# A change to a kernel

A Trainium2 kernel in Tile for eight cores. Each change is traced through the code before it is run; then its result is given, and at the end why.

## The inputs

From the reference program:

~~~python
D_MODEL = 1024
BATCH = 1
SEQ = 512
DEPTH = 2
ROPE_THETA = 10000.0
NORM_EPS = 1e-6
Q_BLOCK = 128
NEG_INF = -1e30
N_BRANCHES = 3
DIFF_HEADS = 4
DIFF_HEAD_DIM = 64
DIFF_V_DIM = 2 * DIFF_HEAD_DIM
DIFF_WIDTH = DIFF_HEADS * DIFF_V_DIM
DIL_PATTERNS = ((128, 1), (512, 4), (2048, 16))
DIL_HEADS = 4
DIL_HEAD_DIM = 64
DIL_WIDTH = DIL_HEADS * DIL_HEAD_DIM
MLA_HEADS = 8
MLA_NOPE_DIM = 64
MLA_ROPE_DIM = 32
MLA_V_DIM = 64
MLA_Q_LORA = 768
MLA_KV_LORA = 256
MLA_WIDTH = MLA_HEADS * MLA_V_DIM
MLP_HIDDEN = 4 * D_MODEL
IN_COLS = (2 * DIFF_HEADS * 2 * DIFF_HEAD_DIM + DIFF_WIDTH
           + len(DIL_PATTERNS) * 3 * DIL_HEADS * DIL_HEAD_DIM
           + MLA_Q_LORA + MLA_KV_LORA + MLA_ROPE_DIM
           + N_BRANCHES * D_MODEL)
kernel_name = "hybrid_gated_diff_dilated_mla_encoder"
_drawn_inputs = setup_float32
def setup_float32(seed: int = 0) -> dict:
    key = jax.random.key(0)
    ks = jax.random.split(key, 20)
    def nrm(k, shape, fan_in):
        return jax.random.normal(k, shape, jnp.float32) * (fan_in ** -0.5)
    def gain(k, shape):
        return 1.0 + 0.05 * jax.random.normal(k, shape, jnp.float32)
    return {
        "x": jax.random.normal(ks[0], (BATCH, SEQ, D_MODEL), jnp.float32),
        "w_in": nrm(ks[1], (DEPTH, D_MODEL, IN_COLS), D_MODEL),
        "b_gate": 0.01 * jax.random.normal(ks[2], (DEPTH, N_BRANCHES, D_MODEL), jnp.float32),
        "g_mix": gain(ks[3], (DEPTH, D_MODEL)),
        "diff_lambda": 0.1 * jax.random.normal(ks[4], (DEPTH, 4, DIFF_HEAD_DIM), jnp.float32),
        "g_diff": gain(ks[5], (DEPTH, DIFF_V_DIM)),
        "g_cq": gain(ks[6], (DEPTH, MLA_Q_LORA)),
        "g_ckv": gain(ks[7], (DEPTH, MLA_KV_LORA)),
        "w_uq": nrm(ks[8], (DEPTH, MLA_Q_LORA, MLA_HEADS * (MLA_NOPE_DIM + MLA_ROPE_DIM)), MLA_Q_LORA),
        "w_ukv": nrm(ks[9], (DEPTH, MLA_KV_LORA, MLA_HEADS * (MLA_NOPE_DIM + MLA_V_DIM)), MLA_KV_LORA),
        "w_o_diff": nrm(ks[10], (DEPTH, DIFF_WIDTH, D_MODEL), DIFF_WIDTH),
        "w_o_dil": nrm(ks[11], (DEPTH, DIL_WIDTH, D_MODEL), DIL_WIDTH),
        "w_o_mla": nrm(ks[12], (DEPTH, MLA_WIDTH, D_MODEL), MLA_WIDTH),
        "w_out": nrm(ks[13], (DEPTH, D_MODEL, D_MODEL), D_MODEL),
        "g_mlp": gain(ks[14], (DEPTH, D_MODEL)),
        "w_up": nrm(ks[15], (DEPTH, D_MODEL, MLP_HIDDEN), D_MODEL),
        "w_down": nrm(ks[16], (DEPTH, MLP_HIDDEN, D_MODEL), MLP_HIDDEN),
        "g_final": gain(ks[17], (D_MODEL,)),
    }
def setup_float32(seed=0):
    import zlib
    import numpy as np
    out = dict(_drawn_inputs(seed))
    spreads = {}
    factors = {'b_gate': 8.0, 'g_cq': 8.0, 'g_ckv': 8.0}
    for name, (base, spread) in spreads.items():
        noise = np.random.default_rng([zlib.crc32(name.encode()), seed]).standard_normal(out[name].shape)
        drawn = base * np.exp(spread * noise) if base else spread * noise
        out[name] = jnp.asarray(drawn.astype(out[name].dtype))
    for name, factor in factors.items():
        out[name] = (out[name] * factor).astype(out[name].dtype)
    return out
def setup_inputs():
    return {k: jnp.asarray(v).astype(jnp.bfloat16) for k, v in setup_float32(0).items()}
~~~

## The kernel

This version passes the check below. Parts that the changes do not touch are left out, as marked.

~~~python
import math
import ml_dtypes
import numpy as np
import concourse.bass as bass
from concourse import mybir
BF = mybir.dt.bfloat16
F32 = mybir.dt.float32
FH = mybir.dt.float16
I32 = mybir.dt.int32
ALU = mybir.AluOpType
AF = mybir.ActivationFunctionType
AX = mybir.AxisListType
G = [list(range(8))]
RANKS = ("core_a", "core_b", "hbm")
NEG = -1e30
# ... lines 16 to 22 stand in the diff
def _tables():
    pos_n = np.array([64 * (q // 64) + 4 * (q % 16) + (q % 64) // 16 for q in range(512)])
    inv64 = 10000.0 ** (-np.arange(32) / 32.0)
    inv32 = 10000.0 ** (-np.arange(16) / 16.0)
    f64 = np.tile(inv64, 4)
    t = {}
    a = f64[:, None] * pos_n[None, :]
    t["ropen"] = np.stack([np.cos(a), np.sin(a)], 1).astype(np.float16)
    own = np.array([[4 * n + 2 * hf + c for c in range(2) for n in range(128)] for hf in range(2)])
    a = f64[None, :, None] * own[:, None, :]
    t["ropeo"] = np.stack([np.cos(a), np.sin(a)], 2).astype(np.float16)
    t["ropeq"] = (0.125 * np.stack([np.cos(a), np.sin(a)], 2)).astype(np.float16)
    ident = np.eye(128)
    t["idh"] = ident.astype(np.float16)
    t["idb"] = ident.astype(ml_dtypes.bfloat16)
# ... lines 38 to 60 left out
    sc = 96.0 ** -0.5
    t["ropem"] = np.stack([np.cos(a), np.sin(a) * sgn[None, :, None]], 2).astype(np.float32)
    a = f32_[:, None] * pos_n[None, :]
    t["ropemq"] = (sc * np.stack([np.cos(a), np.sin(a) * sgn[:, None]], 1)).astype(np.float32)
    return t
def kernel(tc, ins, outs):
    nc = tc.nc
    out = outs[0]
    pid = nc.sync.partition_id()
    half = pid % 2
    hd64 = (pid // 2) * 64
    hd128 = (pid // 2) * 128
    pe_half = nc.tensor.partition_id() % 2
    OWN = nc.tensor.snap(pe_half * 32)
# ... lines 75 to 77 left out
    tabs = {k: nc.inline_tensor(v, name="tab_" + k) for k, v in _tables().items()}
    with (
        tc.sbuf_pool(name="cst", bufs=1) as cp,
        tc.sbuf_pool(name="wts", bufs=1) as wp,
        tc.sbuf_pool(name="act", bufs=1) as ap,
        tc.psum_pool(name="ps", bufs=1) as psp,
        tc.manual_schedule(engines={mybir.EngineType.SP, mybir.EngineType.PE}),
    ):
        BANKS = {"pj": 2, "rp": 1, "sc": 2, "tp": 2, "o": 1}
        def ps(tag, dt=F32):
# ... lines 88 to 109 stand in the diff
            return t
        onesb = cp.tile([128, 128], BF, name="onesb")
        nc.vector.memset(onesb[:], 1.0)
        onesf = cp.tile([128, 128], F32, name="onesf")
        nc.vector.memset(onesf[:], 1.0)
        onec = cp.tile([128, 1], BF, name="onec")
# ... lines 116 to 121 stand in the diff
            nc.gpsimd.tensor_copy(corner, dep["ap"])
        def dma(dst, src):
            nc.sync.dma_start(out=dst, in_=src)
        def ld(t, src, n):
            step = t.shape[1] // n
            for i in range(n):
                dma(t[:, i * step:(i + 1) * step], src[:, i * step:(i + 1) * step])
            return t
        def loader(l):
            w = W[l] = {}
            w_in = ins["w_in"][l].rearrange("(k p) n -> p k n", p=128)
            def l_wc():
                t = w["wc"] = wp.tile([128, 8, 128], BF, name="wc")
                dma(t[:], w_in[:, :, bass.ds(3840 + pid * 128, 128)])
                t = w["wkr"] = wp.tile([128, 8, 64], BF, name="wkr")
                dma(t[:, :, 0:32], w_in[:, :, 4864:4896])
            def l_wd():
                wd = wp.tile([128, 3, 8, 128], BF, name="wd")
                for i in (1, 0, 2):
                    for k in (0, 4):
                        dma(wd[:, i, k:k + 4], w_in[:, k:k + 4, bass.ds(512 * i + hd128, 128)])
                w["wd"] = wd
            def l_wl():
                t = wp.tile([128, 4608], BF, name="wl")
                if l == 1:
                    after(t[0:1, 0:1])
                wl = t[:].rearrange("p (k a d) -> p k a d", k=8, a=9)
                for i, (g, t) in enumerate([(0, 0), (1, 0), (2, 0), (1, 1), (2, 1), (2, 2), (0, 1), (0, 2), (1, 2)]):
                    dma(wl[:, :, i], w_in[:, :, bass.ds(1536 + g * 768 + t * 256 + hd64, 64)])
                w["wl"] = wl
            def l_wuq():
                t = w["wuq"] = wp.tile([128, 6, 128], BF, name="wuq")
                dma(t[:, :, 0:96], ins["w_uq"][l].rearrange("(k p) n -> p k n", p=128)[:, :, bass.ds(pid * 96, 96)])
                t = w["wkv"] = wp.tile([128, 2, 128], BF, name="wkv")
                dma(t[:], ins["w_ukv"][l].rearrange("(k p) n -> p k n", p=128)[:, :, bass.ds(pid * 128, 128)])
            def l_wg():
                wg = wp.tile([128, 3, 8, 128], BF, name="wg")
                for i in range(3):
                    for k in (0, 4):
                        dma(wg[:, i, k:k + 4], w_in[:, k:k + 4, bass.ds(4896 + 1024 * i + pid * 128, 128)])
                w["wg"] = wg
            def l_wo():
                for nm, key, n in (("woa", "w_o_diff", 4), ("wob", "w_o_dil", 2), ("woc", "w_o_mla", 4)):
                    t = wp.tile([128, n, 1024], BF, name=nm)
                    w[nm] = ld(t[:], ins[key][l].rearrange("(k p) n -> p k n", p=128), n)
            fs = dict(wc=l_wc, wd=l_wd, wuq=l_wuq, wl=l_wl, wg=l_wg, wo=l_wo, second=lambda: load_second(l))
# ... lines 168 to 170 left out
            return go
        def load_second(l):
            w = W[l]
            t = wp.tile([128, 8, 1024], BF, name="wout", tag="wA")
            w["wout"] = ld(t[:], ins["w_out"][l].rearrange("(k p) n -> p k n", p=128), 8)
            t = wp.tile([128, 4096], BF, name="wup")
            w["wup"] = ld(t[:].rearrange("p (k n) -> p k n", k=8), ins["w_up"][l].rearrange("(k p) n -> p k n", p=128), 4)
            t = wp.tile([128, 4096], BF, name="wdn")
            w["wdn"] = ld(t[:].rearrange("p (k n) -> p k n", k=4), ins["w_down"][l].rearrange("(k p) n -> p k n", p=128), 4)
# ... lines 180 to 193 stand in the diff
            ropek0 = cT["ropek0"] = cp.tile([64, 2, 512], FH, name="ropek0")
            dma(ropek0[:, :, 0:256], tabs["ropeo"][bass.ds(half, 1), 0:64].rearrange("o p a n -> p (o a) n"))
            dma(ropek0[:, :, 256:512], tabs["ropeo"][bass.ds(1 - half, 1), 0:64].rearrange("o p a n -> p (o a) n"))
            ropeqk = cT["ropeqk"] = cp.tile([128, 2, 256], FH, name="ropeqk")
            dma(ropeqk[0:64], tabs["ropeq"][bass.ds(half, 1), 0:64].rearrange("o p a n -> p (o a) n"))
            dma(ropeqk[64:128], tabs["ropeo"][bass.ds(half, 1), 64:128].rearrange("o p a n -> p (o a) n"))
        def load_masks():
            mask0 = cT["mask0"] = cp.tile([128, 2, 512], BF, name="mask0_c")
# ... lines 202 to 208 stand in the diff
        g0 = cp.tile([128, 16], F32, name="g0")
        gv = cp.tile([128, 40], F32, name="gv")
        def first_vector():
            gp = ps("rp", BF)
            nc.tensor.transpose(gp[:, 0:16], vec0[:], idb[0:16, 0:16])
            nc.vector.tensor_copy(g0[:], gp[:, 0:16])
        def other_vectors():
            gp = ps("rp", BF)
            nc.tensor.transpose(gp[:, 0:40], vec[:], idb[0:40, 0:40])
            nc.vector.tensor_copy(gv[:], gp[:, 0:40])
        hb = cp.tile([128, 6], F32, name="hb")
        nlam = cp.tile([128, 2], F32, name="nlam")
        gdf = cp.tile([128, 2], F32, name="gdf")
        def late_vectors():
            gp2 = ps("rp", BF)
            nc.tensor.transpose(gp2[:, 0:8], vec2[0:8, :], idb[0:8, 0:8])
            nc.vector.tensor_scalar(hb[:], gp2[:, 2:8], 0.5, None, op0=ALU.mult)
            lprod = cp.tile([128, 2, 2, 64], F32, name="lprod")
            lsum = cp.tile([128, 2, 2], F32, name="lsum")
            for l in range(2):
                li = 0.8 - 0.6 * math.exp(-0.3 * l)
                nc.vector.tensor_scalar(gdf[:, l:l + 1], gp2[:, l:l + 1], 1.0 - li, None, op0=ALU.mult)
                nc.gpsimd.tensor_tensor(lprod[:, l], lamr[:, l, 0::2, :], lamr[:, l, 1::2, :], op=ALU.mult)
            nc.vector.reduce_sum(lsum[:], lprod[:], axis=AX.X)
            lexp = cp.tile([128, 2, 2], F32, name="lexp")
            nc.scalar.activation(lexp[:].rearrange("p a b -> p (a b)"), lsum[:].rearrange("p a b -> p (a b)"), AF.Exp)
            for l in range(2):
                li = 0.8 - 0.6 * math.exp(-0.3 * l)
                nc.vector.scalar_tensor_tensor(
                    nlam[:, l:l + 1], lexp[:, l, 1:2], -li, lexp[:, l, 0:1], op0=ALU.add, op1=ALU.subtract
# ... lines 239 to 243 left out
        def rsqrt(a, shape, nm):
            y = ap.tile(shape, F32, name="rs_y", tag="rs_y" + nm)
            t = ap.tile(shape, F32, name="rs_t", tag="rs_t" + nm)
            nc.vector.tensor_scalar(
                y[:].bitcast(I32), a.bitcast(I32), -0.5, MAGIC, op0=ALU.mult, op1=ALU.add
            )
            for _ in range(2):
                nc.vector.tensor_tensor(t[:], y[:], y[:], op=ALU.mult)
                nc.vector.scalar_tensor_tensor(t[:], t[:], -0.5, a, op0=ALU.mult, op1=ALU.mult)
                nc.vector.scalar_tensor_tensor(y[:], t[:], 1.5, y[:], op0=ALU.add, op1=ALU.mult)
            return y
        def ag_tiles(t_="ag"):
            return [ap.tile([128, 8, 128], FH, name=t_, tag=f"{t_}{q}") for q in range(4)]
        def ag_send(cc, tiles, src, q, s0=0):
            return cc.remote_dma_broadcast_einops(
                tiles[q][:], src[:, 2 * q:2 * q + 2, :].rearrange("p b n -> p (b n)"),
                remote_sem=cc.sems[s0 + q], repeat="R p f -> S p R f")
        def alltoall(dst, src, stream):
            with tc.collective(replica_groups=G, shared_outs=[dst], sems=1, stream=stream) as cc:
                inc = cc.remote_dma_broadcast_einops(dst, src, remote_sem=cc.sems[0], rearrange="R p S f -> S p R f")
                cc.wait_inc(cc.sems[0], inc, acquire=[dst])
        def hview(tiles, k):
            return tiles[k // 2][:, :, (k % 2) * 64:(k % 2) * 64 + 64]
        def hcls(tiles, k, off):
            b = (k % 2) * 64
            return tiles[k // 2][:, :, bass.ds(off + b, 32)].rearrange("p r (c j) -> p c r j", c=2)
        def clear(p_):
            nc.tensor.matmul(p_, onesb[:, 0:p_.shape[0]], zz[:, 0:p_.shape[1]], start=True, stop=False)
        b2 = cp.tile([128, 256], FH, name="b2")
        k2 = cp.tile([128, 256], FH, name="k2")
        k1 = cp.tile([128, 256], FH, name="k1")
        k0 = cp.tile([128, 512], FH, name="k0")
        nc.gpsimd.memset(k0[64:128, :], 0.0)
        nc.gpsimd.memset(b2[64:128, :], 0.0)
        nc.gpsimd.memset(k2[64:128, :], 0.0)
# ... lines 279 to 288 stand in the diff
        R = slice(64, 96)
        class Pre:
            def __init__(self, x, gcol, lo):
                self.x, self.gcol, self.lo = x, gcol, lo
                self.hi = ap.tile([128, 8, 64], FH, name="hi", tag="hsend")
                if lo:
                    self.lw = ap.tile([128, 8, 64], FH, name="lw", tag="lo")
                    self.sq = ap.tile([128, 8, 64], F32, name="sqf", tag="fd")
                else:
                    self.sq = ap.tile([128, 8, 64], BF, name="sq", tag="sq")
                self.sp = ps("o")
                self.rsn = ap.tile([128, 8, 64], F32, name="rsn")
            def part(self, b0, b1):
                bs = slice(b0, b1)
                g = bc(g0[:, self.gcol + b0:self.gcol + b1], 64)
                nc.vector.tensor_tensor(self.hi[:, bs], self.x[:, bs], g, op=ALU.mult)
                nc.scalar.activation(self.sq[:, bs], self.x[:, bs], AF.Square)
                if self.lo:
                    for b in range(b0, b1):
                        nc.vector.scalar_tensor_tensor(self.lw[:, b], self.x[:, b], g0[:, self.gcol + b:self.gcol + b + 1],
                                                       self.hi[:, b], op0=ALU.mult, op1=ALU.subtract)
            def sums(self, b0, b1):
# ... lines 311 to 321 stand in the diff
                for q in range(2):
                    bs = slice(4 * q, 4 * q + 4)
                    nc.gpsimd.tensor_tensor(h[:, bs], self.hi[:, bs], bcm(self.rs[:], 4), op=ALU.mult)
                hn = [ap.tile([128, 8, 128], FH, name="agn", tag=f"agn{q}") for q in range(4)]
                with tc.collective(replica_groups=G, shared_outs=[t[:] for t in hn], sems=4, stream="hn") as cc:
                    for q in range(4):
                        inc = ag_send(cc, hn, h, q)
                    for q in range(4):
                        cc.wait_inc(cc.sems[q], inc, acquire=[hn[q][:]])
                rso = ap.tile([128, 2, 8, 16], F32, name="rso")
                nc.scalar.activation(rso[:], self.rsn[:, :, bass.ds(AOWN, 32)].rearrange("p r (c j) -> p c r j", c=2), AF.Copy)
                return hn, self.rsn[:].rearrange("p r n -> p (r n)"), rso[:].rearrange("p c r j -> p (c r j)")
# ... lines 334 to 347 stand in the diff
            alltoall(crecv[:], csend[:], "c")
            for i in range(n):
                nc.tensor.matmul(krp[64:128, 0:64], wkr[:, i % 8], terms[i // 8][:, i % 8], start=(i == 0), stop=(i == n - 1))
            rs = pre.rs
            kt1 = ap.tile([128, 64], F32, name="kt1")
            kt2 = ap.tile([128, 64], F32, name="kt2")
            nc.vector.tensor_tensor(kt1[R], krp[R, 0:64], ropem[R, 0], op=ALU.mult)
            nc.vector.tensor_tensor(kt2[R], krp[96:128, 0:64], ropem[R, 1], op=ALU.mult)
            kr = ap.tile([128, 64], F32, name="kr")
            nc.vector.tensor_tensor(kr[R], kt1[R], kt2[R], op=ALU.add)
            krs = ap.tile([32, 2, 64], FH, name="krs")
            if pre.lo:
                nc.vector.tensor_tensor(kr[R], kr[R], rs[R], op=ALU.mult)
                nc.vector.tensor_copy(krs[:, 0], kr[R])
                krh = ap.tile([128, 64], F32, name="krh")
                nc.vector.tensor_copy(krh[R], krs[:, 0])
                nc.vector.tensor_tensor(krs[:, 1], kr[R], krh[R], op=ALU.subtract)
            else:
                nc.vector.tensor_tensor(krs[:, 0], kr[R], rs[R], op=ALU.mult)
            return crecv, krs
        def mla_norm(l, crecv, krs, ms):
            prec = l == 0
            c3 = crecv[:]
            csq = ap.tile([128, 8, 64], F32 if prec else BF, name="csq", tag="fd" if prec else "sq")
            nc.scalar.activation(csq[:], c3, AF.Square)
            cg = ap.tile([128, 8, 64], F32, name="cg", tag="fa")
            nc.vector.tensor_tensor(cg[:], c3, bc(gv[:, 24 + 8 * l:32 + 8 * l], 64), op=ALU.mult)
            sp = ps("o")
# ... lines 376 to 381 left out
            nc.vector.tensor_scalar(em[:], ms[:], 1e-6, None, op0=ALU.mult)
            mc = ap.tile([128, 2, 64], F32, name="msc")
            nc.vector.scalar_tensor_tensor(mc[:, 0], sp[:, 0:64], 1.0 / 768, em[:], op0=ALU.mult, op1=ALU.add)
            nc.vector.scalar_tensor_tensor(mc[:, 1], sp[:, 64:128], 1.0 / 256, em[:], op0=ALU.mult, op1=ALU.add)
            rs = rsqrt(mc[:], [128, 2, 64], "c")
            ch = ap.tile([128, 8, 64], FH, name="ch", tag="ch")
            tgt = ap.tile([128, 8, 64], F32, name="cf", tag="fb") if prec else ch
            nc.vector.tensor_tensor(tgt[:, 6:8], cg[:, 6:8], bcm(rs[:, 1], 2), op=ALU.mult)
            nc.vector.tensor_tensor(tgt[:, 0:6], cg[:, 0:6], bcm(rs[:, 0], 6), op=ALU.mult)
            terms, tiles = [ch], [ag_tiles()]
            if prec:
                cl = ap.tile([128, 8, 64], FH, name="cl", tag="lo")
                nc.scalar.activation(ch[:], tgt[:], AF.Copy)
                nc.vector.tensor_tensor(cl[:], tgt[:], ch[:], op=ALU.subtract)
                terms.append(cl)
                tiles.append(ag_tiles("al"))
            nr = 64 * len(terms)
            krr = ap.tile([32, 8, 128], FH, name="krr")
            krv = krr[:].rearrange("p r f -> p (r f)")[:, 0:8 * nr].rearrange("p (r f) -> p r f", r=8)
            flat = [t for ts in tiles for t in ts]
            with tc.collective(replica_groups=G, shared_outs=[t[:] for t in flat] + [krv], sems=len(flat) + 1, stream="m") as cc:
                for i, tt in enumerate(terms):
                    for q in (3, 0, 1, 2):
                        inc = ag_send(cc, tiles[i], tt, q, 4 * i)
                cc.remote_dma_broadcast_einops(krv, krs[:].rearrange("p a n -> p (a n)")[:, 0:nr],
                                               remote_sem=cc.sems[len(flat)], repeat="R p f -> S p R f")
                for i, t in enumerate(flat):
                    cc.wait_inc(cc.sems[i], inc, acquire=[t[:]])
                cc.wait_inc(cc.sems[len(flat)], inc, acquire=[krv])
            return tiles, krv
        def mla_qkv(l, tiles, krv):
            w = W[l]
            prec = l == 0
            wuq = w["wuq"]
            nc.gpsimd.tensor_copy(wuq[:, :, 96:112], wuq[:, :, 80:96])
            nc.gpsimd.tensor_copy(wuq[:, :, 112:128], wuq[:, :, 64:80])
# ... lines 418 to 421 left out
            for i in range(nt):
                nc.gpsimd.tensor_copy(kc[R, i].rearrange("p (r n) -> p r n", r=8), krv[:, :, i * 64:(i + 1) * 64])
            kvp = ps("pj")
            for i in range(2 * nt):
                nc.tensor.matmul(kvp[:], w["wkv"][:, i % 2], hview(tiles[i // 2], 6 + i % 2), start=(i == 0), stop=(i == 2 * nt - 1))
            nc.scalar.activation(kc[0:64, 0], kvp[0:64], AF.Copy)
            nc.scalar.activation(mvx[64:128], kvp[64:128], AF.Copy)
            if prec:
                nc.vector.tensor_tensor(kc[0:64, 1], kvp[0:64], kc[0:64, 0], op=ALU.subtract)
            qp = ps("pj")
            for i in range(6 * nt):
                nc.tensor.matmul(qp[:], wuq[:, i % 6], hview(tiles[i // 6], i % 6), start=(i == 0), stop=(i == 6 * nt - 1))
            sc = 96.0 ** -0.5
# ... lines 435 to 441 left out
            if prec:
                qf = ap.tile([128, 512], F32, name="qf", tag="fb")
                nc.vector.tensor_tensor(qf[R], qt1[R], qt2[R], op=ALU.add)
                nc.scalar.activation(mq[R, 0], qf[R], AF.Copy)
                nc.vector.tensor_tensor(mq[R, 1], qf[R], mq[R, 0], op=ALU.subtract)
            else:
                nc.vector.tensor_tensor(mq[R, 0], qt1[R], qt2[R], op=ALU.add)
            return mq, kc, mvx
        def scaled(pp, nt, rsv):
            xs = ap.tile([128, 512], FH, name="rp_x", bufs=5)
            nc.vector.tensor_tensor(xs[:, 0:nt], pp[:, 0:nt], rsv, op=ALU.mult)
            return xs
        def plain(pp, nt):
            xs = ap.tile([128, 512], FH, name="rp_x", bufs=5)
            nc.scalar.activation(xs[:, 0:nt], pp[:, 0:nt], AF.Copy)
            return xs
# ... lines 458 to 461 left out
            nc.vector.tensor_tensor(t2[0:np_, 0:nt], xs[0:np_, 0:nt], stab, op=ALU.mult)
            return t1, t2
        def rot(t12, nt, outs_, np_=128):
            t1, t2 = t12
            rp = ps("rp")
            nc.tensor.matmul(rp[0:np_, 0:nt], cT["idh"][0:np_, 0:np_], t1[0:np_, 0:nt], start=True, stop=False)
            nc.tensor.matmul(rp[0:np_, 0:nt], cT["perm"][0:np_, 0:np_], t2[0:np_, 0:nt], start=False, stop=True)
            for dst, rows in outs_:
                nc.scalar.activation(dst, rp[rows, 0:nt], AF.Copy)
# ... lines 471 to 477 stand in the diff
            os4 = osend[:].rearrange("p s (a c j) -> p s a c j", a=2, c=2)
            def proj(cols, rhs_fn, n, m=128, tag="pj"):
                p_ = ps(tag)
                for k in range(8):
                    nc.tensor.matmul(p_[0:m, 0:n], cols(k), rhs_fn(k), start=(k == 0), stop=(k == 7))
                return p_
            def pair(i):
                return lambda k: wl[:, k, i:i + 2, :].rearrange("p a d -> p (a d)")
            own = lambda k: hcls(hn, k, OWN)
            oth = lambda k: hcls(hn, k, OTH)
# ... lines 488 to 495 left out
            mT = ap.tile([128, 4, 4, 128], FH, name="mT", tag="mT")
# ... lines 497 to 537 left out
            def transposed(pbs, dgs, kts, dst, eng):
                tp = ps("tp")
# ... lines 540 to 544 left out
                src = tp[:, 0:n * 128].rearrange("p (a b) -> p a b", a=n)
# ... lines 546 to 557 left out
            def s_diff(qt):
                for sub in range(2):
                    rows = slice(64 * sub, 64 * sub + 64)
                    sp = ps("sc")
# ... lines 562 to 580 left out
                nc.vector.tensor_scalar(msd[:], st["ss"][:], 1.0 / 128, 1e-6, op0=ALU.mult, op1=ALU.add)
# ... lines 582 to 585 left out
                tpd = ps("tp", FH)
# ... lines 587 to 593 left out
                s0, s1 = ps("sc"), ps("sc")
# ... lines 595 to 616 left out
            def vt_mla():
                vt = ps("rp", FH)
                for kt in range(4):
                    nc.tensor.transpose(vt[:, kt * 64:(kt + 1) * 64], mvx[64:128, kt * 128:(kt + 1) * 128],
                                        idh[64:128, 64:128])
                mv = st["mv"] = ap.tile([128, 4, 64], FH, name="mv")
                nc.vector.tensor_copy(mv[:].rearrange("p a b -> p (a b)"), vt[:, 0:256])
            def s_mla(qt):
                sp = ps("sc")
# ... lines 626 to 631 left out
            def t_mla(qt):
                pb, ls = st["M", qt]
                transposed([pb], [diag(ls)], range(4), mT[:, :, qt, :], "AVAV"[qt])
            def v_mla(qt):
                if qt == 0:
                    st["om"] = ps("o")
                om = st["om"]
                qs = slice(qt * 128, (qt + 1) * 128)
                for kt in range(4):
                    nc.tensor.matmul(om[0:64, qs], st["mv"][:, kt], mT[:, kt, qt, :], start=(kt == 0), stop=(kt == 3))
                dst = omsend[:, 2 * qt:2 * qt + 2, :].rearrange("p a b -> p (a b)")
                if qt % 2:
                    nc.vector.tensor_copy(dst, om[0:64, qs])
                else:
                    nc.scalar.activation(dst, om[0:64, qs], AF.Copy)
            def gate_proj(i):
# ... lines 648 to 661 stand in the diff
            rot(t_dk, 512, [(dk[:], slice(0, 128))])
            rot(t_dq, 256, [(dq[:], slice(0, 128))])
            vps = ps("tp", FH)
            for kt in range(4):
                nc.tensor.transpose(vps[:, kt * 128:(kt + 1) * 128], vx[:, kt * 128:(kt + 1) * 128], idh[:])
            nc.scalar.activation(dv[:].rearrange("p a b -> p (a b)"), vps[:, 0:512], AF.Copy)
            t_b1 = pre_rot(x_b1, 256, ropeq[:, 0], ropeq[:, 1])
            pp = proj(pair(2), own, 256)
            x_b2 = plain(pp, 256)
            t_b2 = pre_rot(x_b2, 256, ropeqk[:, 0], ropeqk[:, 1])
            mtiles, krv = mla_norm(l, crecv, krs, ms)
            pp = proj(pair(4), own, 256)
            x2v = plain(pp, 256)
# ... lines 675 to 677 left out
            pp = ps("pj")
            for i, fn in enumerate((own, oth)):
                for k in range(8):
                    nc.tensor.matmul(pp[:, i * 256:(i + 1) * 256], pair(6)(k), fn(k), start=(k == 0), stop=(k == 7))
            x0v = plain(pp, 512)
# ... lines 683 to 686 left out
            pp = proj(lambda k: wl[:, k, 8], own, 256, m=64)
            x1v = ap.tile([64, 256], FH, name="x1v")
            nc.scalar.activation(x1v[:], pp[0:64, 0:256], AF.Copy)
# ... lines 690 to 692 left out
            vp, vp1 = ps("tp", FH), ps("tp", FH)
            for i in range(8):
                if i < 4:
                    src, rows = x0v[64:128, i * 128:(i + 1) * 128], slice(64, 128)
                elif i < 6:
                    src, rows = x1v[:, (i - 4) * 128:(i - 3) * 128], slice(0, 64)
                else:
                    src, rows = x2v[64:128, (i - 6) * 128:(i - 5) * 128], slice(64, 128)
# ... lines 701 to 738 left out
            y0, y1 = ps("sc"), ps("sc")
# ... lines 740 to 753 left out
            y2 = ps("pj")
# ... lines 755 to 788 left out
            with tc.collective(replica_groups=G, shared_outs=[t[:] for t in h2t], sems=4, stream="h2") as cc:
                for q in range(4):
                    inc = ag_send(cc, h2t, h2, q)
                for q in range(4):
                    cc.wait_inc(cc.sems[q], inc, acquire=[h2t[q][:]])
# ... lines 794 to 804 left out
            ups = [ps("pj"), ps("pj"), ps("sc"), ps("sc")]
# ... lines 806 to 820 left out
            with tc.collective(replica_groups=G, shared_outs=[t[:] for t in recvs], sems=4, stream="p") as cc:
                for q in range(4):
                    for j in range(2):
                        b = 2 * q + j
                        dp = ps("tp")
# ... lines 826 to 829 left out
                    inc = cc.remote_dma_broadcast_einops(
                        recvs[q][:], sends[q][:].rearrange("p s b n -> p s (b n)"), remote_sem=cc.sems[q],
                        rearrange="R p S f -> S p R f")
                for q in range(4):
                    cc.wait_inc(cc.sems[q], inc, acquire=[recvs[q][:]])
            t3 = ap.tile([128, 8, 64], F32, name="t3", tag="fb")
            def total(q):
                bs = slice(2 * q, 2 * q + 2)
                sp = ps("tp")
                for r in range(8):
                    nc.tensor.matmul(sp[:, 0:128], idb[:], recvs[q][:, r, :], start=(r == 0), stop=(r == 7))
                nc.vector.tensor_tensor(t3[:, bs], sp[:, 0:128].rearrange("p (b n) -> p b n", b=2), bcm(r2[:], 2), op=ALU.mult)
                nc.vector.tensor_tensor(x3[:, bs], t3[:, bs], x2[:, bs], op=ALU.add)
            if l == 1:
                return x3, total
            pre = Pre(x3, 8, False)
            ht = ag_tiles()
            with tc.collective(replica_groups=G, shared_outs=[t[:] for t in ht] + [pre.rsn[:]], sems=5, stream="h") as cc:
                for q in range(4):
                    total(q)
                    pre.part(2 * q, 2 * q + 2)
                    inc = ag_send(cc, ht, pre.hi, q)
                    if q:
                        pre.sums(2 * q - 2, 2 * q)
                pre.sums(6, 8)
                inc = pre.stats(cc, cc.sems[4])
                for q in range(4):
                    cc.wait_inc(cc.sems[q], inc, acquire=[ht[q][:]])
                cc.wait_inc(cc.sems[4], inc, acquire=[pre.rsn[:]])
            dep["ap"] = ht[3][0:1, 0, 0:1]
# ... lines 860 to 883 stand in the diff
        st = ps("o")
        fp_ = [ps("pj", FH), ps("sc", FH)]
        for q in range(4):
            bs = slice(2 * q, 2 * q + 2)
            total(q)
            nc.vector.tensor_tensor(hf[:, bs].rearrange("p b (j c) -> p b c j", c=4),
                                    x[:, bs].rearrange("p b (c j) -> p b c j", c=4),
                                    bc(gv[:, 16 + 2 * q:18 + 2 * q], 64).rearrange("p b (c j) -> p b c j", c=4), op=ALU.mult)
            nc.scalar.activation(sq[:, bs].rearrange("p b (j c) -> p b c j", c=4),
                                 x[:, bs].rearrange("p b (c j) -> p b c j", c=4), AF.Square)
            for b in range(2 * q, 2 * q + 2):
                nc.tensor.transpose(fp_[b // 4][0:64, (b % 4) * 128:(b % 4 + 1) * 128], hf[:, b], cT["idh"][:])
                nc.tensor.matmul(st[0:64, 0:1], sq[:, b], onec[:], start=(b == 0), stop=(b == 7))
        ms = ap.tile([64, 1], F32, name="msf")
        nc.vector.tensor_scalar(ms[:], st[0:64, 0:1], 1.0 / 1024, 1e-6, op0=ALU.mult, op1=ALU.add)
        rs = rsqrt(ms[:], [64, 1], "f")
        frt = wp.tile([128, 8, 1024], BF, name="frecv", tag="wA")
        fsend = ap.tile([64, 1024], BF, name="fsend", tag="xrow")
        NF = 2
        wf = 1024 // NF
        fr = [frt[0:64].rearrange("p r f -> p (r f)")[:, i * 8 * wf:(i + 1) * 8 * wf].rearrange("p (r f) -> p r f", r=8)
              for i in range(NF)]
        with tc.collective(replica_groups=G, shared_outs=fr, sems=NF, stream="f") as cc:
            for i in range(NF):
                cs = slice(i * wf, (i + 1) * wf)
                if i == 0:
                    nc.vector.tensor_scalar(fsend[:, cs], fp_[i][0:64, 0:512], rs[:], None, op0=ALU.mult)
                else:
                    nc.scalar.activation(fsend[:, cs], fp_[i][0:64, 0:512], AF.Copy, scale=rs[:])
                inc = cc.remote_dma_broadcast_einops(fr[i], fsend[:, cs], remote_sem=cc.sems[i], repeat="R p f -> S p R f")
            for i in range(NF):
                cc.wait_inc(cc.sems[i], inc, acquire=[fr[i]])
# ... lines 916 to 918 left out
~~~

## The check

Each version is built for the chip and then run in the instruction-level simulator with its race detector on. The run must end, and the outputs must be finite and agree with the reference within bounds. A version can fail by a data race, a semaphore race, a deadlock, NaN or inf, wrong values, a read of memory that it has not written, or a refusal by the build. The simulator fills memory that was never written with NaN and refuses most reads of bytes that still belong to an earlier tile. Tile gives a tile its slot at its first write; tiles of one tag take their slots in the order in which the code first writes them, while other ready work may be reordered; a deadlock over slots is found when the kernel is built. The race detector takes semaphore waits and drains, with what follows from them, as order. Queue order serves between TensorE's matmuls and transposes, except in the row-tile case below; on another engine it does not order a compute instruction's write after an earlier compute instruction's read, whatever the distance. It also counts as data races, when nothing orders them, two engines on one PSUM bank and 32-partition quadrant, reads included; two matmuls from different row tiles of one tiling mode into one bank and quadrant; and two Pool instructions in which different Q7 cores both read or both write the same 16 partitions, the cores being counted from each operand's start partition. A wait on an engine's compute instruction covers its earlier compute instructions. Most reads of SBUF or PSUM bytes last written under another tensor's name are refused, padding included.

## Change 1, to the kernel above

~~~diff
--- before.py
+++ after.py
@@ -16,7 +16,6 @@
 MAGIC = 1597463007.0
 def input_shard_spec():
     return {
-        "x": (None, RANKS, None),
         "w_up": (None, None, RANKS),
         "w_down": (None, RANKS, None),
     }
@@ -88,22 +87,29 @@
             return psp.tile([128, 512 if dt == F32 else 1024], dt, tag=tag, bufs=BANKS[tag], name=tag)
         def adma(dst, src):
             nc.scalar.dma_start(out=dst, in_=src)
+        idb = cp.tile([128, 128], BF, name="idb_c")
+        idh_c = cp.tile([128, 128], FH, name="idh_c")
+        vec0 = cp.tile([16, 128], BF, name="vec0")
+        adma(idb[:], tabs["idb"][:])
+        adma(vec0[:], ins["g_mix"].rearrange("l (b p) -> (l b) p", p=128))
+        adma(idh_c[:], tabs["idh"][:])
+        xall = [ap.tile([128, 1024], BF, name="xall", tag=f"al{i}") for i in range(4)]
+        for i in range(4):
+            nc.sync.dma_start(out=xall[i][:], in_=ins["x"][0, i * 128:(i + 1) * 128])
         xrow = ap.tile([64, 1024], BF, name="xrow", tag="xrow")
-        nc.sync.dma_start(out=xrow[:], in_=ins["x"][0])
         vec = cp.tile([40, 128], BF, name="vec")
         vec2 = cp.tile([32, 128], BF, name="vec2")
-        idb = cp.tile([128, 128], BF, name="idb_c")
-        adma(idb[:], tabs["idb"][:])
-        vec0 = cp.tile([16, 128], BF, name="vec0")
-        adma(vec0[:], ins["g_mix"].rearrange("l (b p) -> (l b) p", p=128))
-        for l in range(2):
-            adma(vec[24 + 8 * l:30 + 8 * l, :], ins["g_cq"][l].rearrange("(b p) -> b p", p=128))
-            adma(vec[30 + 8 * l:32 + 8 * l, :], ins["g_ckv"][l].rearrange("(b p) -> b p", p=128))
-        adma(vec[0:16, :], ins["g_mlp"].rearrange("l (b p) -> (l b) p", p=128))
-        adma(vec[16:24, :], ins["g_final"].rearrange("(b p) -> b p", p=128))
         lamr = cp.tile([128, 2, 4, 64], BF, name="lamr")
-        adma(lamr[:].rearrange("p l a d -> p (l a d)"),
-             ins["diff_lambda"].rearrange("l a d -> (l a d)").partition_broadcast(128))
+        def load_vecs():
+            for l in range(2):
+                dma(vec[24 + 8 * l:30 + 8 * l, :], ins["g_cq"][l].rearrange("(b p) -> b p", p=128))
+                dma(vec[30 + 8 * l:32 + 8 * l, :], ins["g_ckv"][l].rearrange("(b p) -> b p", p=128))
+            dma(vec[0:16, :], ins["g_mlp"].rearrange("l (b p) -> (l b) p", p=128))
+            dma(vec[16:24, :], ins["g_final"].rearrange("(b p) -> b p", p=128))
+            dma(vec2[0:2, :], ins["g_diff"][:, :])
+            dma(vec2[2:8, :], ins["b_gate"].rearrange("l i d -> (l i) d")[:, bass.ds(pid * 128, 128)])
+            dma(lamr[:].rearrange("p l a d -> p (l a d)"),
+                ins["diff_lambda"].rearrange("l a d -> (l a d)").partition_broadcast(128))
         def const(key, shape, dt, src=None):
             t = cp.tile(shape, dt, name=key + "_c")
             nc.sync.dma_start(out=t[:], in_=tabs[key][:] if src is None else src)
@@ -116,6 +122,8 @@
         nc.vector.memset(onec[:], 1.0)
         zz = cp.tile([128, 512], BF, name="zz")
         nc.vector.memset(zz[:], 0.0)
+        warm = cp.tile([128, 1], F32, name="warm")
+        nc.scalar.activation(warm[:], onec[:], AF.Exp)
         W = {}
         dep = {}
         def after(corner):
@@ -180,14 +188,13 @@
         ropem = cp.tile([128, 2, 64], F32, name="ropem_c")
         ropemq = cp.tile([128, 2, 512], F32, name="ropemq_c")
         load = [loader(0), loader(1)]
-        dma(vec2[0:2, :], ins["g_diff"][:, :])
-        dma(vec2[2:8, :], ins["b_gate"].rearrange("l i d -> (l i) d")[:, bass.ds(pid * 128, 128)])
-        load[0]("wd", "wc")
-        dma(ropem[64:96], tabs["ropem"][bass.ds(pid, 1)].rearrange("o p a n -> p (o a) n"))
+        load[0]("wd")
+        nc.sync.dma_start(out=xrow[:], in_=ins["x"][0, bass.ds(pid * 64, 64)])
+        load[0]("wc")
         cT = {}
         def load_tables():
             cT["perm"] = const("perm", [128, 128], FH)
-            cT["idh"] = const("idh", [128, 128], FH)
+            cT["idh"] = idh_c
             cT["ropen"] = const("ropen", [128, 2, 512], FH)
             ropeq = cT["ropeq"] = cp.tile([128, 2, 256], FH, name="ropeq")
             dma(ropeq[:], tabs["ropeq"][bass.ds(half, 1)].rearrange("o p a n -> p (o a) n"))
@@ -202,7 +209,10 @@
             dma(mask0[:], tabs["mask0"][bass.ds(half, 1)].rearrange("o p a n -> p (o a) n"))
             cT["mask12"] = const("mask12", [128, 256], BF)
         load_tables()
-        load[0]("wl", "wuq")
+        load[0]("wl")
+        load_vecs()
+        dma(ropem[64:96], tabs["ropem"][bass.ds(pid, 1)].rearrange("o p a n -> p (o a) n"))
+        load[0]("wuq")
         dma(ropemq[64:96], tabs["ropemq"][:])
         load_masks()
         load[0]("wg", "wo")
@@ -279,10 +289,48 @@
         nc.gpsimd.memset(k1[0:64, :], 0.0)
         osend = ap.tile([128, 8, 64], FH, name="osend")
         nc.gpsimd.memset(osend[64:128], 0.0)
+        ptags = ["pj", "sc", "tp"]
+        ss = ap.tile([128, 4], F32, name="ss")
+        junk = ap.tile([128, 1024], BF, name="junk", tag="fd")
+        junk2 = ap.tile([128, 1024], BF, name="junk2", tag="sq")
+        for i in range(4):
+            if i % 2 == 0:
+                nc.scalar.activation(junk[:], xall[i][:], AF.Square, accum_out=ss[:, i:i + 1])
+            else:
+                nc.vector.tensor_tensor_reduce(junk2[:], xall[i][:], xall[i][:], 1.0, 0.0, ALU.mult, ALU.add, ss[:, i:i + 1])
+        first_vector()
+        def turned(rows, dt, ident, dst, scale):
+            for q in range(4):
+                p_ = ps(ptags[q % 3], dt)
+                for j in range(2):
+                    b = 2 * q + j
+                    for i in range(4):
+                        nc.tensor.transpose(p_[:, j * 512 + i * 128:j * 512 + (i + 1) * 128],
+                                            rows[i][:, b * 128:(b + 1) * 128], ident[:])
+                for j in range(2):
+                    b = 2 * q + j
+                    o_ = hview(dst, b).rearrange("p r (c j) -> p r c j", c=4)
+                    i_ = p_[:, j * 512:(j + 1) * 512].rearrange("p (r j c) -> p r c j", r=8, c=4)
+                    sc = g0[:, b:b + 1] if scale else 1.0
+                    if j == 0:
+                        nc.scalar.activation(o_, i_, AF.Copy, scale=sc)
+                    elif scale:
+                        nc.vector.tensor_scalar(o_, i_, sc, None, op0=ALU.mult)
+                    else:
+                        nc.vector.tensor_copy(o_, i_)
+        xT = [ap.tile([128, 8, 128], BF, name="xT", tag=f"ag{q}") for q in range(4)]
+        turned(xall, BF, idb, xT, False)
+        mst = ap.tile([128, 4], F32, name="mst")
+        nc.vector.tensor_scalar(mst[:], ss[:], 1.0 / 1024, 1e-6, op0=ALU.mult, op1=ALU.add)
+        rst = rsqrt(mst[:], [128, 4], "t")
+        xn = [ap.tile([128, 1024], FH, name="xn", tag=("fa", "fb", "fc", "fe")[i]) for i in range(4)]
+        for i in range(4):
+            nc.vector.tensor_scalar(xn[i][:], xall[i][:], rst[:, i:i + 1], None, op0=ALU.mult)
+        hn0 = ag_tiles("agn")
+        turned(xn, FH, idh_c, hn0, True)
         xp = ps("tp", BF)
         for b in range(8):
             nc.tensor.transpose(xp[:, b * 64:(b + 1) * 64], xrow[:, b * 128:(b + 1) * 128], idb[0:64, 0:64])
-        first_vector()
         x = ap.tile([128, 8, 64], F32, name="x", tag="x", bufs=2)
         nc.vector.tensor_copy(x[:].rearrange("p b (c j) -> p b c j", c=4),
                               xp[:, 0:512].rearrange("p (b j c) -> p b c j", b=8, c=4))
@@ -311,11 +359,13 @@
                 for b in range(b0, b1):
                     nc.tensor.matmul(self.sp[:, 0:64], (onesf if self.lo else onesb)[:], self.sq[:, b],
                                      start=(b == 0), stop=(b == 7))
-            def stats(self, cc, sem):
+            def own_stats(self):
                 self.ms = ms = ap.tile([128, 64], F32, name="ms")
                 nc.vector.tensor_scalar(ms[:], self.sp[:, 0:64], 1.0 / 1024, 1e-6, op0=ALU.mult, op1=ALU.add)
-                self.rs = rs = rsqrt(ms[:], [128, 64], "a")
-                inc = cc.remote_dma_broadcast_einops(self.rsn[:], rs[:], remote_sem=sem, repeat="R p f -> S p R f")
+                self.rs = rsqrt(ms[:], [128, 64], "a")
+            def stats(self, cc, sem):
+                self.own_stats()
+                inc = cc.remote_dma_broadcast_einops(self.rsn[:], self.rs[:], remote_sem=sem, repeat="R p f -> S p R f")
                 return inc
             def normed(self):
                 self.h = h = ap.tile([128, 8, 64], FH, name="h", tag="hn")
@@ -334,14 +384,22 @@
         def mla_c(l, pre, ht):
             w = W[l]
             terms = [pre.hi, pre.lw] if pre.lo else [pre.hi]
-            src = [ht, pre.lt] if pre.lo else [ht]
             wkr = w["wkr"]
+            wcs = [w["wc"]]
+            if pre.lo:
+                wcs = [wp.tile([128, 8, 128], BF, name=f"wcg{i}") for i in range(2)]
+                for k in range(8):
+                    g = g0[:, k:k + 1]
+                    nc.gpsimd.tensor_scalar(wcs[0][:, k], w["wc"][:, k], g, None, op0=ALU.mult)
+                for k in range(8):
+                    g = g0[:, k:k + 1]
+                    nc.gpsimd.scalar_tensor_tensor(wcs[1][:, k], w["wc"][:, k], g, wcs[0][:, k], op0=ALU.mult, op1=ALU.subtract)
             nc.gpsimd.tensor_copy(wkr[:, :, 32:48], wkr[:, :, 16:32])
             nc.gpsimd.tensor_copy(wkr[:, :, 48:64], wkr[:, :, 0:16])
             cps, krp = ps("pj"), ps("rp")
-            n = 8 * len(src)
+            n = 8 * len(wcs)
             for i in range(n):
-                nc.tensor.matmul(cps[:], w["wc"][:, i % 8], hview(src[i // 8], i % 8), start=(i == 0), stop=(i == n - 1))
+                nc.tensor.matmul(cps[:], wcs[i // 8][:, i % 8], hview(ht, i % 8), start=(i == 0), stop=(i == n - 1))
             csend = ap.tile([128, 8, 64], F32, name="csend", tag="fa")
             nc.scalar.activation(csend[:].rearrange("p b n -> p (b n)"), cps[:], AF.Copy)
             crecv = ap.tile([128, 8, 64], F32, name="crecv", tag="fc")
@@ -471,7 +529,11 @@
         def layer(l, x, pre, ht):
             w = W[l]
             ms, rs = pre.ms, pre.rs
-            hn, rsn, rso = pre.normed()
+            if l == 0:
+                hn, hd = hn0, hn0
+            else:
+                hn, rsn, rso = pre.normed()
+                hd = ht
             perm, idh, ropen, ropeq, ropek0, ropeqk, mask0, mask12 = (
                 cT[k][:] for k in ("perm", "idh", "ropen", "ropeq", "ropek0", "ropeqk", "mask0", "mask12"))
             wl = w["wl"]
@@ -648,14 +710,14 @@
                 pp = proj(lambda k: w["wg"][:, i, k], lambda k: hview(hn, k), 512)
                 nc.scalar.activation(gsend[:, :, i, :], pp[:].rearrange("p (s n) -> p s n", s=8), AF.Tanh,
                                      bias=hb[:, 3 * l + i:3 * l + i + 1], scale=0.5)
-            pp = proj(lambda k: w["wd"][:, 1, k], lambda k: hview(ht, k), 512)
-            x_dk = scaled(pp, 512, rsn)
-            pp = proj(lambda k: w["wd"][:, 0, k], lambda k: hcls(ht, k, OWN), 256, tag="sc")
-            x_dq = scaled(pp, 256, rso)
-            pp = proj(lambda k: w["wd"][:, 2, k], lambda k: hview(ht, k), 512, tag="sc")
+            pp = proj(lambda k: w["wd"][:, 1, k], lambda k: hview(hd, k), 512)
+            x_dk = plain(pp, 512) if l == 0 else scaled(pp, 512, rsn)
+            pp = proj(lambda k: w["wd"][:, 0, k], lambda k: hcls(hd, k, OWN), 256, tag="sc")
+            x_dq = plain(pp, 256) if l == 0 else scaled(pp, 256, rso)
+            pp = proj(lambda k: w["wd"][:, 2, k], lambda k: hview(hd, k), 512, tag="sc")
             t_dk = pre_rot(x_dk, 512, ropen[:, 0], ropen[:, 1])
             t_dq = pre_rot(x_dq, 256, ropeq[:, 0], ropeq[:, 1])
-            vx = scaled(pp, 512, rsn)
+            vx = plain(pp, 512) if l == 0 else scaled(pp, 512, rsn)
             crecv, krs = mla_c(l, pre, ht)
             pp = proj(pair(0), own, 256)
             x_b1 = plain(pp, 256)
@@ -860,24 +922,12 @@
             load[1]("wg", "wo")
             return x3, pre, ht
         pre = Pre(x, 0, True)
-        ht = ag_tiles()
-        pre.lt = ag_tiles("al")
-        with tc.collective(replica_groups=G, shared_outs=[t[:] for t in ht + pre.lt] + [pre.rsn[:]], sems=9, stream="h") as cc:
-            pre.part(0, 8)
-            for q in range(4):
-                inc = ag_send(cc, ht, pre.hi, q)
-            for q in range(4):
-                inc = ag_send(cc, pre.lt, pre.lw, q, 4)
-            pre.sums(0, 8)
-            inc = pre.stats(cc, cc.sems[8])
-            for q in range(4):
-                cc.wait_inc(cc.sems[q], inc, acquire=[ht[q][:]])
-            for q in range(4):
-                cc.wait_inc(cc.sems[4 + q], inc, acquire=[pre.lt[q][:]])
-            cc.wait_inc(cc.sems[8], inc, acquire=[pre.rsn[:]])
+        pre.part(0, 8)
+        pre.sums(0, 8)
+        pre.own_stats()
         other_vectors()
         late_vectors()
-        x, pre, ht = layer(0, x, pre, ht)
+        x, pre, ht = layer(0, x, pre, xT)
         x, total = layer(1, x, pre, ht)
         hf = ap.tile([128, 8, 64], FH, name="hf", tag="hsend")
         sq = ap.tile([128, 8, 64], BF, name="sqx", tag="sq")
~~~

### Trace

1. Hunks in order.
 - Spec: `"x"` leaves `input_shard_spec`.
 - Early loads: `idb`, `vec0`, `idh_c` on the ACT queue; four `xall` tiles (tags `al0`..`al3`) by SP; the `vec`, `vec2`, `lamr` loads move into `load_vecs`.
 - `warm`: one Exp into a [128,1] tile.
 - Load order: `xrow` after `wd`; `ropem` and `load_vecs` after `wl`; `cT["idh"] = idh_c`.
 - Local norm: `ss`, `junk` (`fd`), `junk2` (`sq`), `turned` on PSUM tags pj/sc/tp, `xT` (`ag{q}`), `xn` (`fa`,`fb`,`fc`,`fe`), `hn0` (`agn{q}`).
 - `stats` is split, giving `own_stats`.
 - `mla_c`: `wcg0`, `wcg1`, and the right operand becomes `ht` = `xT`.
 - `layer`: `hn`, `hd` are `hn0` in layer 0, with `plain` for `scaled`.
 - Tail: the first "h" collective goes; `layer(0, x, pre, xT)`.

2. Input rows. With no entry in the spec, does `ins["x"]` hold 512 rows? `w_in` has no entry either and is indexed by `pid` over full columns, so an unlisted input is whole. `xall[i]` takes rows 128i..128i+127, and the last trip ends at 512. `xrow` takes `bass.ds(pid * 64, 64)`, 448..511 on core 7. `ropem` is also chosen by `pid`, which matches these rows. `xrow` is written before the `xp` transposes, with Tile's wait.

3. Moved loads. `load_vecs` is a closure over `dma`; it is called after `dma` exists. It writes `vec` rows 0:16, 16:24, 24:30, 30:32, 32:38, 38:40, so all 40 are written before `other_vectors`. `vec2[0:8]` is covered by 0:2 and 2:8. `lamr` is full. The SP order is fixed, and `wl` waits on `after` only when `l == 1`, so nothing before `load_vecs` waits for PE work that needs `vec`. No cycle there.

4. Sums of squares. For i = 0, 2 ACT squares into `junk` and puts the sum in `ss[:, 0]`, `ss[:, 2]`; for i = 1, 3 VectorE fills columns 1 and 3. All four columns are written before `mst`. The accumulators are fp32 and the bf16 junk is never read. Is `tensor_tensor_reduce` with these positional arguments accepted? Read as scale 1.0, start 0.0, mult, add, accumulator, it gives sum x². The Trainium skill does not treat this builder's signature; nothing printed contradicts it. Both inputs are the same tile, so they start in the same quadrant.

5. `turned`, first call. `ps(tag, BF)` is [128,1024] of 2 bytes: 2048 bytes, one bank. For q = 0: pj, b = 0, 1; eight 128-column outputs fill columns 0..1023. q = 1 uses sc, q = 2 tp, q = 3 pj's second slot. A transpose writes the input dtype, and the identity is BF with BF rows, FH with FH rows. Every run is 128 elements long, even and aligned, so the half-word pairing in the Trainium skill's PSUM page lands properly.

6. Bank conflict? For j = 0 ACT reads columns 0:512 and for j = 1 VectorE reads 512:1024 of the same bank and quadrants. Unordered, that is a counted race. Both are accesses to one tile, and Tile's bank tracker serializes same-bank pairs of different engines within a tensor. The PE transposes into the slot's next tile wait on the release, which depends on all readers. Closed.

7. Layout. Input column is 64r + 4j + c; the view `(r j c) -> r c j` writes r, 16c + j. `pos_n` for q = 64r + 16c + j is 64r + 4j + c: equal. Token 0 goes to column 0, token 5 to r = 0, c = 1, j = 1, column 17, and `pos_n[17]` = 5. Token 511 goes to r = 7, c = 3, j = 15, column 63. `hview(dst, b)` selects tile b // 2 and half b % 2, so all 128 columns of each tile are written.

8. Normalised values. `rst` is [128,4] with the token on the partition; `xn[i]` multiplies row tile i by column i, which is right before the transpose. Then the feature is on the partition and `g0[:, b:b+1]` is g_mix[0] block b. `first_vector` stands before, so `g0` is written. Two fp16 roundings occur, as with the old `hi` then `h`. ACT with a pointer scale and Copy is a form the final block also uses.

9. Slots. `al{q}`: `xall` has its last readers in the `xn` multiplies, then `ag_tiles("al")` in `mla_norm`. `ag{q}`: `xT` is read by the `cps` matmuls, then `ag_tiles()` in `mla_norm`, after `mla_c` in the code. `fa`, `fb`, `fc`: `xn` dies at the second `turned`; `csend`, `cf`, `crecv` come later. `fd`: `junk` then `sqf`. `sq`: `junk2` then later squares. Could a peer's remote write hit `crecv` while this core still reads `xn[2]`? `crecv` is listed in `shared_outs`, whose ready signals hold peers until the slot is free here. The removed "h" exchange was not needed for that.

10. PE cycle? PE order is `gp`, 32 transposes, 32 transposes, `xp`, sums, vectors. The second set waits on VectorE for `rst`, which needs only `ss`. PSUM slots are freed by copies that need `g0` at most. `xp` takes a tp slot after both `turned` tp tiles. No later PE instruction feeds an earlier one.

11. Removed waits. With the first collective go the waits on `ht`, `lt` and `rsn`. Their layer 0 readers: `mla_c` now takes `xT`, the three `wd` projections take `hn0`, and the scalings are conditional on `l`. `rsn` of the first `Pre` is created and never written; the printed code reads it in `normed` and writes it in `stats`, neither called for it. Layer 1's "h" collective still names its own `ht` and `rsn`. `ms` and `rs` exist through `own_stats`, and `pre.rs` serves `kr`. Some layer lines are left out; the printed uses of `rsn` and `rso` are all guarded.

12. `mla_c`. Old sum: wc·(hi + lw) = wc·(x g). New: `wcs[0]` = bf16(wc g), `wcs[1]` = wc g − `wcs[0]`, both times x. `xT` holds bf16 x exactly. The residual error is near 2^-17, small beside the fp16 work downstream. i = 0..7 uses `wcs[0]`, 8..15 `wcs[1]`, start at 0, stop at 15. In layer 1 `wcs` is `[w["wc"]]`, n = 8. `krp` still runs n trips over `terms`, 2 × 8 and 1 × 8, so the lengths agree.

13. Pool legality. Operands are all SBUF, the scalar is fp32 [128,1], and every operand starts at partition 0, so each core stays on its own 16 partitions; the read of `wcs[0]` is also waited for by Tile. Is `scalar_tensor_tensor` allowed on Pool? The Trainium skill does not say either way for it. It states no restriction other than PSUM, and none is touched. This stays a residual risk of refusal.

14. Space. `wcg0`, `wcg1` add 4 KiB, `junk2` raises `sq` by 1 KiB, and small tiles are added. Whether `fe` existed is unprinted. Growth is small beside about 208 KiB, and the full total cannot be formed from the printed lines.

15. Layer 0 reuse. `hn0` is held under `agn{q}` until `gate_proj`; layer 1's `normed` takes the same tags afterwards. `wc` for layer 1 must wait for the Pool reads, an ordinary tracked dependency. `hcls(hn0, k, OWN)` has the same column layout as the gathered tiles had.

16. Weighing. No certain fault was found. The riskiest new access is the pair of ACT and VectorE reads of one bank in `turned`, closed by both reading the one tile `p_`. Remaining doubt is with the two newly used instruction forms, steps 4 and 13, and the left-out layer lines. The forecast is a pass.

Verdict before the run: it passes the check (chance of passing: 80 in 100).

### Result

The version was refused by the build.

~~~text
ValueError: I-485: Engine Pool is invalid for TensorScalarPtr instruction. Must be DVE. A scalar_tensor_tensor runs only on the Vector engine (DVE), and the compiler refuses the program. Use nc.vector.scalar_tensor_tensor
~~~

## Trying a fix

Step 13 left this refusal open. I-485's TensorScalarPtr on Pool is the added `nc.gpsimd.scalar_tensor_tensor` writing `wcs[1][:, k]`, eight trips in `mla_c`; the message allows DVE only. The residual therefore needs `nc.vector`. No other printed line puts this form on Pool; the message does not name `tensor_scalar`, which stays on Pool.

~~~diff
--- before.py
+++ after.py
@@ -394,5 +394,5 @@
                 for k in range(8):
                     g = g0[:, k:k + 1]
-                    nc.gpsimd.scalar_tensor_tensor(wcs[1][:, k], w["wc"][:, k], g, wcs[0][:, k], op0=ALU.mult, op1=ALU.subtract)
+                    nc.vector.scalar_tensor_tensor(wcs[1][:, k], w["wc"][:, k], g, wcs[0][:, k], op0=ALU.mult, op1=ALU.subtract)
             nc.gpsimd.tensor_copy(wkr[:, :, 32:48], wkr[:, :, 16:32])
             nc.gpsimd.tensor_copy(wkr[:, :, 48:64], wkr[:, :, 0:16])
~~~

VectorE already runs this form with an fp32 pointer scalar in `Pre.part`. Both tensor inputs start at partition 0, Tile waits for the Pool write of `wcs[0]`, and no tile or count changes. The cycle risk is small, since `wcs[0]` needs only `wc` and `g0`. What remains is a fault that the refusal hid: the Pool `tensor_scalar` with a pointer scalar, left-out lines, or slots. A pass is likely. Chance of passing: 80 in 100.

The patched version was refused by the build.

~~~text
ValueError: Not enough space for pool "act" with 106.90625 kb per partition, max_allocated=0 in MemoryType.SB. There was 104.65625 kb per partition left
Pool allocated at kernel.py:81
~~~

### A second try, on top of the first

The Pool refusal is gone; the first cause held, and a space fault that it hid now shows. Pool "act" asks for 106.90625 KiB per partition where 104.65625 are left: 2.25 short. `cst` and `wts` are opened before it, so the change's additions there shrink the remainder: `wcg0` and `wcg1` are each 8 x 128 x 2 = 2048 bytes, 4 KiB of `wts`. Step 14 named them but formed no total. A repair must free 2.25 KiB; one tile is too little. Both can share 2 KiB `act` slots: `xn[0]` and `xn[1]` leave `fa` and `fb` after the second `turned`, while `csend` (`fa`) needs the finished `cps` and `cf` (`fb`) comes in `mla_norm`. Shrinking `junk2` would give only 1 KiB.

~~~diff
--- before.py
+++ after.py
@@ -388,5 +388,5 @@
             wcs = [w["wc"]]
             if pre.lo:
-                wcs = [wp.tile([128, 8, 128], BF, name=f"wcg{i}") for i in range(2)]
+                wcs = [ap.tile([128, 8, 128], BF, name=f"wcg{i}", tag=("fa", "fb")[i]) for i in range(2)]
                 for k in range(8):
                     g = g0[:, k:k + 1]
~~~

`wts` loses 4 KiB and `act` gains nothing, since `csend` and `cf` already size both tags at 2048 bytes: 108.65625 KiB against 106.90625. The slot order is `xn`, `wcg`, then `csend` or `cf`, each waiting only for earlier work. A left-out tile under `fa` or `fb` that lives across the `cps` matmuls could close a cycle, and the simulator has not yet judged the remaining hunks, so races or wrong values stay possible. Chance of passing: 77 in 100.

The patched version passed the check.

The patched version passed, so the engine move and the shared slots together satisfy the build, the simulator and the race detector; it was not run on a chip. Both faults are cured. The residual leaves Pool for VectorE, and each `wcg` tile now waits for its `xn` slot. That no left-out tile under `fa` or `fb` closes a cycle was a guess that the build bears out.

## Why change 1 failed

The deciding rule, that a `scalar_tensor_tensor` runs only on VectorE, comes from the message. Operand memory plays no part: all operands are in SBUF and `g` is an fp32 [128,1] column. Before the change every printed instruction of this form stood on `nc.vector`. The neighbouring `nc.gpsimd.tensor_scalar` stays on Pool in the patched version, so that form with a pointer scalar is accepted.

The second fault is one of space. Pools share the SBUF of a partition, and a tag costs its number of slots times its largest tile, while a tile with a tag of its own adds its full size. So new tiles in `wts` can make `act`, opened later, fail. Here `act` grew as well: of the printed tiles under `sq`, `junk2` is the largest by 1 KiB. Tiles whose lifetimes do not overlap can share a tag without more space, if none is larger than the tag's largest tile; in a tag with one slot the later tile then waits for the earlier one's last use.

On a chip. The build refuses this version, so no program exists and nothing reaches a chip.

The trace in hindsight. Steps 13 and 14 went wrong. Step 13 asked "Is `scalar_tensor_tensor` allowed on Pool?" and passed on with "It states no restriction other than PSUM". The absence of a rule was taken as permission, and step 16 left it as remaining doubt in a forecast of a pass.

The printed code gave a sign. Every other printed `scalar_tensor_tensor`, in `rsqrt`, `late_vectors`, `Pre.part` and `mla_norm`, is issued by `nc.vector`, while Pool gets `tensor_tensor`, `tensor_copy` and `memset` before the change. Nothing vouched for the new line.

Step 14 said that the total cannot be formed, yet judged the growth "small beside about 208 KiB". Growth has to be set against the space still free, which was unknown, so this was an open risk of refusal. Step 16 does not list it among the remaining doubts.

Step 4's doubt about `tensor_tensor_reduce` is settled: the patched version keeps that call and passes.

To carry over. When a change issues an instruction on an engine where the kernel has not used it before, check that engine against that instruction; `scalar_tensor_tensor` belongs on VectorE, and a lack of any stated ban for Pool is no evidence that it builds. Weigh new tiles against the space still free, not against the whole of SBUF.
